# A change to a kernel

A Trainium2 kernel in Tile for eight cores. Each change is traced through the code before it is run; then its result is given, and at the end why.

## The inputs

From the reference program:

~~~python
D_MODEL = 1024
BATCH = 1
SEQ = 256
DEPTH = 1
N_HEADS_ATTN = 8
HEAD_DIM = 64
ATTN_WIDTH = N_HEADS_ATTN * HEAD_DIM
MOBA_BLOCK = 256
MOBA_TOPK = 3
Q_CHUNK = 32
ROPE_THETA = 500000.0
ROT_DIM = HEAD_DIM // 4
CONV_WIDTH = 512
CONV_K = 3
N_BRANCH = 2
IN_COLS = 3 * ATTN_WIDTH + 3 * CONV_WIDTH + N_BRANCH * D_MODEL
N_GROUPS = 4
EXPERTS_PER_GROUP = 8
N_EXPERTS = N_GROUPS * EXPERTS_PER_GROUP
TOPK_IN_GROUP = 2
D_EXPERT = 512
MOE_BLOCK = 128
N_MOD = 6
EPS = 1e-6
kernel_name = "hybrid_moba_shortconv_hmoe_block"
_drawn_inputs = setup_float32
def setup_float32(seed: int = 0) -> dict:
    key = jax.random.key(0)
    ks = jax.random.split(key, 24)
    L, D = DEPTH, D_MODEL
    f32 = jnp.float32
    nrm = lambda k, shape, s: jax.random.normal(k, shape, f32) * s
    return {
        "x": nrm(ks[0], (BATCH, SEQ, D), 1.0),
        "c": nrm(ks[1], (BATCH, D), 1.0),
        "w_ada": nrm(ks[2], (L, D, N_MOD * D), 0.5 * D ** -0.5),
        "b_ada": nrm(ks[3], (L, N_MOD * D), 0.02),
        "g_norm1": 1.0 + nrm(ks[4], (L, D), 0.02),
        "g_norm2": 1.0 + nrm(ks[5], (L, D), 0.02),
        "w_in": nrm(ks[6], (L, D, IN_COLS), D ** -0.5),
        "g_q": 1.0 + nrm(ks[7], (L, HEAD_DIM), 0.02),
        "g_k": 1.0 + nrm(ks[8], (L, HEAD_DIM), 0.02),
        "conv_w": nrm(ks[9], (L, CONV_K, CONV_WIDTH), CONV_K ** -0.5),
        "conv_b": nrm(ks[10], (L, CONV_WIDTH), 0.02),
        "w_pa": nrm(ks[11], (L, ATTN_WIDTH, D), ATTN_WIDTH ** -0.5),
        "w_pb": nrm(ks[12], (L, CONV_WIDTH, D), CONV_WIDTH ** -0.5),
        "w_o": nrm(ks[13], (L, D, D), D ** -0.5),
        "w_rg": nrm(ks[14], (L, D, N_GROUPS), D ** -0.5),
        "b_rg": nrm(ks[15], (L, N_GROUPS), 0.01),
        "w_re": nrm(ks[16], (L, D, N_EXPERTS), D ** -0.5),
        "b_re": nrm(ks[17], (L, N_EXPERTS), 0.01),
        "w1": nrm(ks[18], (L, N_EXPERTS, D, D_EXPERT), D ** -0.5),
        "w3": nrm(ks[19], (L, N_EXPERTS, D, D_EXPERT), D ** -0.5),
        "w2": nrm(ks[20], (L, N_EXPERTS, D_EXPERT, D), D_EXPERT ** -0.5),
    }
def setup_float32(seed=0):
    import zlib
    import numpy as np
    out = dict(_drawn_inputs(seed))
    spreads = {}
    factors = {'g_norm1': 5.427,
     'g_norm2': 27.151,
     'g_q': 64.0,
     'g_k': 64.0,
     'conv_b': 54.474,
     'b_rg': 200.0,
     'b_re': 64.0}
    for name, (base, spread) in spreads.items():
        noise = np.random.default_rng([zlib.crc32(name.encode()), seed]).standard_normal(out[name].shape)
        drawn = base * np.exp(spread * noise) if base else spread * noise
        out[name] = __import__('jax').numpy.asarray(drawn.astype(out[name].dtype))
    for name, factor in factors.items():
        out[name] = (out[name] * factor).astype(out[name].dtype)
    return out
def setup_inputs():
    return {k: jnp.asarray(v).astype(jnp.bfloat16) for k, v in setup_float32(0).items()}
~~~

## The kernel

This version passes the check below. Parts that the changes do not touch are left out, as marked.

~~~python
import numpy as np
import concourse.bass as bass
import concourse.tile as tile
from concourse import mybir
ALL = ("core_a", "core_b", "hbm")
BF = mybir.dt.bfloat16
F16 = mybir.dt.float16
F32 = mybir.dt.float32
I32 = mybir.dt.int32
AF = mybir.ActivationFunctionType
ALU = mybir.AluOpType
AX = mybir.AxisListType
EPS = 1e-6
CAP = 32
PIECES = ((0, 512), (512, 256), (768, 256))
WIN = 6
ET = mybir.EngineType
ENGINES = (ET.Pool, ET.Activation, ET.PE, ET.DVE, ET.SP)
GROUPS = [list(range(8))]
def input_shard_spec():
    return {
        "w_ada": (None, None, ALL),
# ... lines 23 to 33 left out
    }
def _const_tables():
    p = np.arange(128)
    pos = np.arange(256, dtype=np.float32)
    inv = (np.float32(500000.0) ** (-np.arange(0, 16, 2, dtype=np.float32) / np.float32(16))).astype(np.float32)
    ang = pos[:, None] * inv[None, :]
    cos, sin = np.cos(ang).astype(np.float32), np.sin(ang).astype(np.float32)
    both = np.concatenate([a.reshape(2, 128, 8).transpose(1, 0, 2).reshape(128, 16) for a in (cos, sin)], axis=1)
    return np.ascontiguousarray(both.astype(np.float32))
def kernel(tc, ins, outs):
# ... lines 44 to 49 left out
    with (tc.sbuf_pool(name="sb", bufs=1) as sb, tc.psum_pool(name="ps", bufs=4) as ps,
          tc.psum_pool(name="ph", bufs=4) as ph):
        def T(shape, dt, name):
            return sb.tile(shape, dt, name=name)
        early = tc.sbuf_pool(name="early", bufs=1)
        early_p = early.__enter__()
        def TE(shape, dt, name):
            return early_p.tile(shape, dt, name=name)
        def P(shape, dt, name):
            return ps.tile(shape, dt, name=name, tag="bank")
        def PH(shape, dt, name):
            return ph.tile(shape, dt, name=name, tag="hold")
        class Ordered:
            def __init__(self, engine):
                self.engine = engine
            def __getattr__(self, name):
                f = getattr(self.engine, name)
                def call(*args, **kwargs):
                    i = f(*args, **kwargs)
                    self.last = tc.keep_in_program_order(i)
                    return i
                return call
        sp = Ordered(nc.sync)
        dma = sp.dma_start
        vec = Ordered(nc.vector)
# ... lines 75 to 77 left out
        mm = pe.matmul
        tr = pe.transpose
        def after(i, j):
            tc.add_manual_dep(i.ins, j.ins.name,
                              mybir.DependencyInfo(mybir.DependencyClass.Sync, mybir.DependencyReason.DATA),
                              reason="order of loads")
        def mask(m, bits):
            vec.tensor_scalar(m.bitcast(I32), m.bitcast(I32), bits, None, op0=ALU.bitwise_and)
        act.preload_act_table_set("natural_log_exp_and_others")
# ... lines 87 to 91 left out
        win = TE([128, 8, 640], BF, "win")
        win_v = ins["w_in"][0].rearrange("(k p) c -> p k c", p=128)
        grow = T([1, 128], BF, "grow")
        crow = T([4, 64], BF, "crow")
        con = T([128, table.shape[1]], F32, "con")
        wro = T([128, 36], BF, "wro")
        wr = T([128, 8, 36], BF, "wr")
        def load_win64(j):
            return dma(out=win[:, :, 64 * j:64 * j + 64], in_=win_v[:, :, bass.ds(pid * 64 + 512 * j, 64)])
        def load_wada(i):
            return dma(out=wada[:, 2 * i:2 * i + 2, :], in_=wada_v[:, 2 * i:2 * i + 2, :])
        dma(out=xt[:, 0, :], in_=ins["x"][0, 0:128, :])
        dma(out=rows[0:8, :], in_=ins["c"][0].rearrange("(k p) -> k p", p=128))
        dma(out=xt[:, 1, :], in_=ins["x"][0, 128:256, :])
        dma(out=rows[8:14, :], in_=ins["b_ada"][0].rearrange("(k p) -> k p", p=128))
        load_wada(0)
        dma(out=rowsg[0:8, :], in_=ins["g_norm1"][0].rearrange("(k p) -> k p", p=128))
        load_wada(1)
        dma(out=rowsg[8:16, :], in_=ins["g_norm2"][0].rearrange("(k p) -> k p", p=128))
        load_wada(2)
        load_wada(3)
        dma(out=grow[:, 0:64], in_=ins["g_q"][0:1, :])
        dma(out=grow[:, 64:128], in_=ins["g_k"][0:1, :])
        for j in (1, 0, 2, 3):
            load_win64(j)
        dma(out=wro[:, 0:4], in_=ins["w_rg"][0])
        dma(out=wro[:, 4:36], in_=ins["w_re"][0])
        dma(out=crow[0:3, :], in_=ins["conv_w"][0])
        dma(out=crow[3:4, :], in_=ins["conv_b"][0:1, :])
        identf = T([128, 128], F32, "identf")
        identb = T([128, 128], BF, "identb")
# ... lines 123 to 131 left out
        pool.memset(trib[:], 0.0)
        pool.affine_select(out=trib[:], in_=trib[:], compare_op=ALU.is_ge, fill=-1e30, base=0,
                           pattern=[[-1, 128]], channel_multiplier=1)
        UO = T([128, 256], BF, "UO")
        pool.memset(UO[:], 1.0)
        pool.affine_select(out=UO[:, 0:128], in_=UO[:, 0:128], compare_op=ALU.is_ge, fill=0.0, base=0,
                           pattern=[[1, 128]], channel_multiplier=-1)
        onesb = T([128, 128], BF, "onesb")
        pool.memset(onesb[:], 1.0)
        onesf = T([128, 32], F32, "onesf")
        pool.memset(onesf[:], 1.0)
        epsc = T([128, 1], F32, "epsc")
        pool.memset(epsc[:], EPS)
        X = T([32, 32, 32], BF, "X")
        pool.tensor_copy(X[:], identf[0:32, 0:32].unsqueeze(2).to_broadcast([32, 32, 32]))
        u = T([128, 258], F32, "u")
        pool.memset(u[0:64, 0:2], 0.0)
        Wc = T([128, 8, 256], BF, "Wc")
        st = T([128, 6], F32, "st")
        pool.memset(st[:], 0.0)
        kc = T([128, 6], F32, "kc")
        for i, v in enumerate((1.04 * 512, 1.04 * 256, 1.04, 4.16, 1.0, 1.0)):
            pool.memset(kc[:, i:i + 1], v)
        SM = T([6, 8], F32, "SM")
        mod_s = T([128, 6], F32, "mod_s")
        mod = T([128, 8, 6], F32, "mod")
        yab = T([64, 8, 256], F16, "yab")
        YAB = T([128, 8, 256], F16, "YAB")
        YA = YAB[0:64]
        PP = T([128, 4, 8, 128], F16, "PP")
        part = [PP[:, i] for i in range(2)]
        PR = [PP[:, 2 + i] for i in range(2)]
        FR = [T([128, 8, 128], F32, "FR%d" % i) for i in range(2)]
# ... lines 165 to 167 left out
        H2 = T([128, 2, 1024], BF, "H2")
        CW = T([128, 2, 36], F32, "CW")
        X1S = T([128, 2, 128], BF, "X1S")
        NP = range(len(PIECES))
        ys = [T([128, w], BF, "ys%d" % n) for n, (_, w) in enumerate(PIECES)]
        YR = [T([128, 8, w // 8], BF, "YR%d" % n) for n, (_, w) in enumerate(PIECES)]
        os_ = [T([128, 2, w // 8], BF, "os%d" % n) for n, (_, w) in enumerate(PIECES)]
        OA = [T([128, 2, 8, w // 8], BF, "OA%d" % n) for n, (_, w) in enumerate(PIECES)]
        L = slice(0, 64)
        with tc.collective(replica_groups=GROUPS,
                           shared_outs=[t[:] for t in (mod, wr, H2, CW, X1S, *FR, *YR, *OA)] + [YA, SM[:], *PR],
                           sems=16) as cc:
            s_mod, s_w, s_s, s_a, s_p0, s_p1, s_h, s_c, s_x, s_y0, s_y1, s_y2, s_o0, s_o1, s_o2, s_f = cc.sems
            bc = cc.remote_dma_broadcast_einops
            colp = P([128, 14], BF, "colp")
            tr(colp[:], rows[:], identb[0:14, 0:14])
            cols = T([128, 30], F32, "cols")
            vec.tensor_copy(cols[:, 0:14], colp[:])
            th = T([128, 8], F32, "th")
            act.activation(th[:], cols[:, 0:8], AF.Exp, scale=-1.0)
            vec.tensor_scalar(th[:], th[:], 1.0, None, op0=ALU.add)
            vec.reciprocal(th[:], th[:])
# ... lines 190 to 200 left out
            modp = P([128, 6], F32, "modp")
            def modp_mm(k):
                for i in range(6):
                    m = mm(modp[:, i:i + 1], lhsT=wada[:, k, 128 * i:128 * i + 128], rhs=sc[:, k:k + 1],
                           start=(k == 0 and i == 0), stop=(k == 7), skip_group_check=True)
                return m
            def x_tr(t):
                for k in range(8):
                    tr(tp[k // 4][:, k % 4, 128 * t:128 * t + 128], xn[:, t, 128 * k:128 * k + 128], identh[:])
# ... lines 210 to 219 left out
            vec.tensor_add(mod_s[:], modp[:], cols[:, 8:14])
            i1 = bc(mod[:], mod_s[:], remote_sem=s_mod, repeat="R p f -> S p R f")
            iw = bc(wr[:], wro[:], remote_sem=s_w, repeat="R p f -> S p R f")
            after(dma(out=con[:], in_=con_d[:]), gate)
            for j in (5, 4):
                load_win64(j)
            wp = T([64, 8, 256], BF, "wp")
            with tc.If(branch < 4) as cmp:
                nc.sync.dma_start(out=wp[:], in_=ins["w_pa"][0].rearrange("(r p) c -> p r c", p=64))
            with cmp.Else():
                nc.sync.dma_start(out=wp[:], in_=ins["w_pb"][0].rearrange("(r p) c -> p r c", p=64))
            wo = T([128, 2, 8, 128], BF, "wo")
            dma(out=wo[:], in_=ins["w_o"][0].rearrange("(b p) (k c) -> p b k c", p=128, c=128))
            last = [dma(out=win[:, 4 * i:4 * i + 4, 384:640],
                        in_=win_v[:, 4 * i:4 * i + 4, bass.ds(pid * 256 + 3072, 256)]) for i in range(2)]
            brow = T([1, 36], BF, "brow")
            dma(out=brow[:, 0:4], in_=ins["b_rg"][0:1, :])
            dma(out=brow[:, 4:36], in_=ins["b_re"][0:1, :])
            def wload(out_, in_):
                i = dma(out=out_, in_=in_)
                if len(last) >= WIN:
                    after(i, last[-WIN])
                last.append(i)
# ... lines 243 to 264 left out
            xoT = T([128, 8, 32], F32, "xoT")
            act.copy(xoT[:], xoT_p[:])
            colg = P([128, 16], BF, "colg")
            tr(colg[:], rowsg[:], identb[0:16, 0:16])
            vec.tensor_copy(cols[:, 14:30], colg[:])
            grp = P([128, 128], F32, "grp")
            mm(grp[:], lhsT=onesb[0:1, :], rhs=grow[:], start=True, stop=True)
            grb = T([128, 2, 64], F32, "grb")
            act.copy(grb[:], grp[:].rearrange("p (a d) -> p a d", a=2))
            cc.wait_inc(s_mod, i1, acquire=[mod[:]])
            modf = mod[:].rearrange("p r f -> p (r f)")
            A1 = T([128, 8], F32, "A1")
            vec.scalar_tensor_tensor(A1[:], modf[:, 8:16], 1.0, cols[:, 14:22], op0=ALU.add, op1=ALU.mult)
            hT = TE([128, 8, 256], F16, "hT")
            KO = (0, 4, 1, 5, 2, 6, 3, 7)
            for k in KO:
                if k >= 4:
                    act.activation(hT[:, k, :], tp[k // 4][:, k % 4, :], AF.Identity, scale=A1[:, k:k + 1], bias=modf[:, k:k + 1])
                else:
                    vec.tensor_scalar(hT[:, k, :], tp[k // 4][:, k % 4, :], A1[:, k:k + 1], modf[:, k:k + 1],
                                      op0=ALU.mult, op1=ALU.add)
            vec.tensor_reduce(st[:, 4:5], modf[:, 16:24], axis=AX.X, op=ALU.max, apply_absolute_value=True)
            pool.tensor_mul(st[:, 4:5], st[:, 4:5], st[:, 4:5])
            A2 = T([128, 8], F32, "A2")
            vec.scalar_tensor_tensor(A2[:], modf[:, 32:40], 1.0, cols[:, 22:30], op0=ALU.add, op1=ALU.mult)
            qkvp = P([128, 2, 192], F32, "qkvp")
            for k in KO:
                for t in range(2):
                    mm(qkvp[:, t, :], lhsT=hT[:, k, 128 * t:128 * t + 128], rhs=win[:, k, 0:192],
                       start=(k == 0 and t == 0), stop=(k == 7), skip_group_check=True)
            cvx = PH([128, 2, 256], F32, "cvx")
            cvb = PH([128, 256], F32, "cvb")
            for k in range(8):
                for (a_, j) in ((0, 0), (1, 2)):
                    mm(cvx[L, a_, :], lhsT=win[:, k, 192 + 64 * j:256 + 64 * j], rhs=hT[:, k, :],
                       start=(k == 0 and a_ == 0), stop=(k == 7), skip_group_check=True)
            for k in range(8):
                mm(cvb[L], lhsT=win[:, k, 256:320], rhs=hT[:, k, :], start=(k == 0), stop=(k == 7))
            ccp = P([128, 4], BF, "ccp")
            tr(ccp[L, :], crow[:], identb[0:4, 0:4])
            gram = P([128, 2, 128], F32, "gram")
            for c2 in range(2):
                for r in range(8):
                    w = wp[:, r, 128 * c2:128 * c2 + 128]
                    mm(gram[:, 0, :], lhsT=w, rhs=w, start=(c2 == 0 and r == 0), stop=(c2 == 1 and r == 7), skip_group_check=True)
            for c2 in range(2):
                for k in range(8):
                    mm(gram[:, 1, :], lhsT=wo[:, c2, k, :], rhs=wo[:, c2, k, :], start=False, stop=(c2 == 1 and k == 7), skip_group_check=True)
            qk_ps = qkvp[:, :, 0:128].rearrange("p t (a d) -> p t a d", a=2)
            sq = T([128, 2, 2, 64], F32, "sq")
            act.activation(sq[:], qk_ps, AF.Square)
            qg = T([128, 2, 2, 64], F32, "qg")
            vec.tensor_mul(qg[:], qk_ps, grb[:].unsqueeze(1).to_broadcast([128, 2, 2, 64]))
            qss = T([128, 4], F32, "qss")
            vec.tensor_reduce(qss[:], sq[:].rearrange("p t a d -> p (t a) d"), axis=AX.X, op=ALU.add)
            scratch = Wc[:].rearrange("p a b -> p (a b)")[:, 0:256]
            sqs = T([64, 4], F32, "sqs")
            act.activation(scratch[:, 0:128].rearrange("p (t d) -> p t d", t=2), qkvp[:, :, 128:192], AF.Square, accum_out=st[:, 2:3])
            act.activation(scratch[L], cvx[L, 0, :], AF.Square, accum_out=sqs[:, 0:1])
            rq = T([128, 2, 2], F32, "rq")
            rqf = rq[:].rearrange("p t a -> p (t a)")
            act.activation(rqf, qss[:], AF.Ln, scale=1.0 / 64, bias=epsc[:])
            act.activation(rqf, rqf, AF.Exp, scale=-0.5)
            q16 = qg[:].rearrange("p t a d -> p (t a) d")[:, :, 0:16].rearrange("p f (h d) -> p f h d", h=2)
            ra = T([128, 4, 2, 8], F32, "ra")
            rb = T([128, 4, 2, 8], F32, "rb")
            c4v = c4.rearrange("p (f d) -> p f d", f=4).unsqueeze(2).to_broadcast([128, 4, 2, 8])
            s4v = s4.rearrange("p (f d) -> p f d", f=4).unsqueeze(2).to_broadcast([128, 4, 2, 8])
            vec.tensor_mul(ra[:], q16, c4v)
# ... lines 334 to 336 left out
            kr = T([128, 2, 64], F32, "kr")
            vec.tensor_mul(kr[:], qg[:, :, 1, :], rq[:, :, 1:2].to_broadcast([128, 2, 64]))
            rq8 = T([128, 2], F32, "rq8")
            vec.tensor_scalar(rq8[:], rq[:, :, 0], 0.125, None, op0=ALU.mult)
            act.activation(scratch[L], cvx[L, 1, :], AF.Square, accum_out=sqs[:, 1:2])
            act.activation(scratch[L], cvb[L], AF.Square, accum_out=sqs[:, 2:3])
            cc4 = T([128, 4], F32, "cc4")
            vec.tensor_copy(cc4[L], ccp[L])
            vec.tensor_reduce(st[:, 0:2], gram[:], axis=AX.X, op=ALU.max)
            c24 = T([64, 4], F32, "c24")
            pool.tensor_mul(c24[:], cc4[L], cc4[L])
            pool.tensor_add(c24[:, 0:1], c24[:, 0:1], c24[:, 1:2])
            pool.tensor_add(c24[:, 0:1], c24[:, 0:1], c24[:, 2:3])
            pool.tensor_mul(sqs[:, 3:4], sqs[:, 0:1], sqs[:, 1:2])
            pool.tensor_mul(sqs[:, 3:4], sqs[:, 3:4], c24[:, 0:1])
            pool.tensor_add(sqs[:, 3:4], sqs[:, 3:4], c24[:, 3:4])
            pool.tensor_mul(st[L, 3:4], sqs[:, 3:4], sqs[:, 2:3])
            xbs = T([128, 256], F32, "xbs")
            act.copy(xbs[L], cvx[L, 0, :])
            qT_p = P([64, 256], F32, "qT_p")
            kT_p = P([64, 256], F32, "kT_p")
            for t in range(2):
                tr(qT_p[:, 128 * t:128 * t + 128], qg[:, t, 0, :], identf[:])
            for t in range(2):
                tr(kT_p[:, 128 * t:128 * t + 128], kr[:, t, :], identf[:])
            qT = T([64, 256], F32, "qT")
            kT = T([64, 256], F32, "kT")
            act.copy(qT[:], qT_p[:])
            vec.tensor_copy(kT[:], kT_p[:])
            stp = P([6, 128], F32, "stp")
            tr(stp[:], st[:], identf[:])
            smx = T([6, 1], F32, "smx")
            vec.tensor_reduce(smx[:], stp[:], axis=AX.X, op=ALU.max)
            ism = bc(SM[:], smx[:], remote_sem=s_s, repeat="R p f -> S p (R f)")
            scp = P([128, 3, 128], F32, "scp")
            mm(scp[:, 0, :], lhsT=identb[:], rhs=trib[:], start=True, stop=False, skip_group_check=True)
            mm(scp[:, 2, :], lhsT=identb[:], rhs=trib[:], start=False, stop=False, skip_group_check=True)
            mm(scp[:, 0, :], lhsT=qT[:, 0:128], rhs=kT[:, 0:128], start=False, stop=True, skip_group_check=True)
            mm(scp[:, 1:3, :], lhsT=qT[:, 128:256], rhs=kT[:], start=False, stop=True, skip_group_check=True)
            y0 = T([128, 256], F32, "y0")
            vec.tensor_mul(u[L, 2:258], cvx[L, 1, :], xbs[L])
            gtp = PH([128, 2, 256], F32, "gtp")
            for j in (1, 0):
                for k in range(8):
                    mm(gtp[:, j, :], lhsT=win[:, k, 384 + 128 * j:512 + 128 * j], rhs=hT[:, k, :],
                       start=(k == 0 and j == 1), stop=(k == 7), skip_group_check=True)
            cc.wait_inc(s_s, ism, acquire=[SM[:]])
            gmx = T([6, 1], F32, "gmx")
            gm_ = P([128, 6], F32, "gm_")
            early.__exit__(None, None, None)
            late = tc.sbuf_pool(name="late", bufs=1, reuse_waits="tile")
            late_p = late.__enter__()
            W2 = late_p.tile([128, 4, 4, 1024], BF, name="W2")
# ... lines 390 to 404 left out
            pn = T([128, 3, 128], BF, "pn")
            act.activation(pex[:, 0, :], scp[:, 0, :], AF.Exp, scale=rq8[:, 0:1], bias=nmx[:, 0:1], accum_out=den[:, 0:1])
            act.activation(pex[:, 1:3, :], scp[:, 1:3, :], AF.Exp, scale=rq8[:, 1:2], bias=nmx[:, 1:2], accum_out=den[:, 1:2])
            vec.tensor_scalar(y0[L], u[L, 2:258], cc4[L, 2:3], cc4[L, 3:4], op0=ALU.mult, op1=ALU.add)
            vec.scalar_tensor_tensor(y0[L], u[L, 1:257], cc4[L, 1:2], y0[L], op0=ALU.mult, op1=ALU.add)
            vec.scalar_tensor_tensor(y0[L], u[L, 0:256], cc4[L, 0:1], y0[L], op0=ALU.mult, op1=ALU.add)
            vec.reciprocal(den[:], den[:])
            vec.tensor_scalar(pn[:, 0, :], pex[:, 0, :], den[:, 0:1], None, op0=ALU.mult)
            vec.tensor_scalar(pn[:, 1:3, :], pex[:, 1:3, :], den[:, 1:2], None, op0=ALU.mult)
            vec.tensor_reduce(gmx[:], SM[:], axis=AX.X, op=ALU.max)
            mm(gm_[:], lhsT=gmx[:].to_broadcast([6, 128]), rhs=identf[0:6, 0:6], start=True, stop=True)
            gmb = T([128, 6], F32, "gmb")
            sb2 = T([128, 3], F32, "sb2")
            rb2 = T([128, 3], F32, "rb2")
            rys = T([128, 1], F32, "rys")
            pT_p = P([128, 3, 128], BF, "pT_p")
            for b in range(3):
                tr(pT_p[:, b, :], pn[:, b, :], identb[:])
            pT = T([128, 3, 128], BF, "pT")
            vec.tensor_mul(gmb[:], gm_[:], kc[:])
            vec.tensor_add(sb2[:, 0:1], gmb[:, 2:3], gmb[:, 3:4])
            vec.tensor_mul(sb2[:, 1:2], sb2[:, 0:1], gmb[:, 0:1])
            vec.tensor_scalar(sb2[:, 2:3], sb2[:, 1:2], gmb[:, 1:2], gmb[:, 4:5], op0=ALU.mult, op1=ALU.mult)
            vec.tensor_scalar(sb2[:], sb2[:], 1e-30, None, op0=ALU.max)
            vec.tensor_scalar(sb2[:].bitcast(I32), sb2[:].bitcast(I32), 1, 0x7F800000, op0=ALU.logical_shift_right,
                              op1=ALU.bitwise_and)
            vec.reciprocal(rb2[:], sb2[:])
            vec.tensor_scalar(rys[:], rb2[:, 0:1], 2.0 ** -49, None, op0=ALU.mult)
            vec.tensor_copy(pT[:], pT_p[:])
            vec.scalar_tensor_tensor(yab[:, 4], y0[L], rys[L], cvb[L], op0=ALU.mult, op1=ALU.mult)
            act.copy(yab[:, 5], yab[:, 4])
            pool.tensor_copy(yab[:, 6:8], yab[:, 4:5].to_broadcast([64, 2, 256]))
            for i in range(2):
                yap = P([64, 256], F32, "yap")
                mm(yap[:, 0:128], lhsT=vsb[:, 0, :], rhs=pT[:, 0, :], start=True, stop=True)
                mm(yap[:, 128:256], lhsT=vsb[:, 0, :], rhs=pT[:, 1, :], start=True, stop=False)
                mm(yap[:, 128:256], lhsT=vsb[:, 1, :], rhs=pT[:, 2, :], start=False, stop=True)
                yap2 = yap[:].unsqueeze(1).to_broadcast([64, 2, 256])
                if i == 0:
                    act.activation(yab[:, 0:2], yap2, AF.Copy, scale=rys[L])
                else:
                    vec.tensor_scalar(yab[:, 2:4], yap2, rys[L], None, op0=ALU.mult)
            ia = bc(YA, yab[:], remote_sem=s_a, rearrange="R p S f -> S p R f")
            gt = T([128, 2, 256], F32, "gt")
            for j in (1, 0):
                act.activation(gt[:, j], gtp[:, j], AF.Exp, scale=-1.0)
                act.activation(gt[:, j], gt[:, j], AF.Ln, bias=onesf[:, 0:1])
                act.activation(gt[:, j], gt[:, j], AF.Exp, scale=-1.0)
            wrf = T([128, 8, 36], F32, "wrf")
            cc.wait_inc(s_w, iw, acquire=[wr[:]])
            vec.tensor_copy(wrf[:], wr[:])
            browf = T([1, 36], F32, "browf")
            vec.tensor_copy(browf[:], brow[:])
            shb = T([128, 8, 32], F32, "shb")
            vec.tensor_copy(shb[:], modf[:, 24:32].unsqueeze(2).to_broadcast([128, 8, 32]))
            lbp = P([32, 36], F32, "lbp")
            for k in range(8):
                mm(lbp[:], lhsT=shb[:, k, :], rhs=wrf[:, k, :], start=(k == 0), stop=False)
            mm(lbp[:], lhsT=onesf[0:1, :], rhs=browf[:], start=False, stop=True)
            lb = T([32, 36], F32, "lb")
            act.copy(lb[:], lbp[:])
            gs = T([128, 8], F32, "gs")
            rsm = T([128, 1], F32, "rsm")
            xsc = T([128, 1], F32, "xsc")
            vec.tensor_mul(rsm[:], rb2[:, 1:2], sb2[:, 0:1])
            vec.tensor_scalar(gs[:], modf[:, 16:24], sb2[:, 1:2], rb2[:, 2:3], op0=ALU.mult, op1=ALU.mult)
            vec.tensor_scalar(xsc[:], sb2[:, 2:3], 2.0 ** 49, None, op0=ALU.mult)
            cc.wait_inc(s_a, ia, acquire=[YA])
            pa = P([128, 2, 256], F32, "pa")
            m16 = T([128, 2, 256], F16, "m16")
            for c2 in range(2):
                for r in range(8):
                    mm(pa[:, c2, :], lhsT=wp[:, r, 128 * c2:128 * c2 + 128], rhs=YA[:, r, :], start=(r == 0), stop=(r == 7))
                vec.scalar_tensor_tensor(m16[:, c2], pa[:, c2], rsm[:], gt[:, c2], op0=ALU.mult, op1=ALU.mult)
            pps = [PH([128, 2, 256], F32, "pp%d" % g) for g in range(4)]
            for c2 in range(2):
                for k in range(8):
                    mm(pps[k // 2][:, k % 2, :], lhsT=wo[:, c2, k, :], rhs=m16[:, c2], start=(c2 == 0 and k % 2 == 0),
                       stop=(c2 == 1), skip_group_check=True)
            ip = []
            for k in range(8):
# ... lines 486 to 514 left out
            for g in range(2):
                cc.wait_inc((s_p0, s_p1)[g], ip[g], acquire=[PR[g]])
                K = slice(4 * g, 4 * g + 4)
                r4 = T([128, 4, 128], F32, "r4_%d" % g)
# ... lines 519 to 563 left out
            act.copy(x1v[:, :, 64:128].rearrange("p s (a d) -> p s a d", a=2),
                     x1p[:, 512:1024].rearrange("p (a s d) -> p s a d", a=2, s=8))
            cc.wait_inc(s_c, ic, acquire=[CW[:]])
            mask = T([128, 2, 32], BF, "mask")
            vec.tensor_tensor(mask[:], CW[:, :, 0:32], CW[:, :, 33:34].to_broadcast([128, 2, 32]), op=ALU.is_ge)
# ... lines 569 to 600 left out
            vec.tensor_mul(pmT[:], pTp[:], mT[:])
            cc.wait_inc(s_h, ih, acquire=[H2[:]])
            xg = T([128, 8, 128], BF, "xg")
            xgp = [PH([128, 4, 128], F32, "xgp%d" % g) for g in range(2)]
# ... lines 605 to 612 left out
            for i in loads:
                if i.ins.engine in before:
                    tc.add_manual_dep(i.ins, before[i.ins.engine].ins.name,
# ... lines 616 to 650 left out
            sl = late_p.tile([128, 512], F32, name="sl")
# ... lines 652 to 655 left out
            for f2 in range(2):
                F = slice(256 * f2, 256 * f2 + 256)
# ... lines 658 to 667 left out
            s_y, s_o = (s_y0, s_y1, s_y2), (s_o0, s_o1, s_o2)
            def down(n, behind=None):
                c0, w = PIECES[n]
                yp = PH([128, w], F32, "yp%d" % n)
                for f in range(4):
                    for e in range(4):
                        mm(yp[32 * e:32 * e + 32, :], lhsT=hidT[:, f, 32 * e:32 * e + 32],
                           rhs=W2[:, e, f, c0:c0 + w], start=(f == 0), stop=(f == 3))
                vec.tensor_mul(ys[n][:], yp[:], g2r[:, c0:c0 + w])
                if behind is not None:
                    after(pool.tensor_copy(ys[n][:, 0:1], ys[n][:, 0:1]), behind)
                iy[n] = bc(YR[n][:], ys[n][:].rearrange("p (s d) -> p s d", s=8), remote_sem=s_y[n],
                           rearrange="R p S f -> S p R f")
            def combine(n):
                c0, w = PIECES[n]
                cc.wait_inc(s_y[n], iy[n], acquire=[YR[n][:]])
                io = 0
                for h in range(2):
# ... lines 686 to 689 left out
                    io += bc(OA[n][:, h], os_[n][:, h], remote_sem=s_o[n], repeat="R p f -> S p R f")
                cc.wait_inc(s_o[n], io, acquire=[OA[n][:]])
                dma(out=out[0, :, c0:c0 + w].rearrange("(h p) d -> p h d", h=2),
                    in_=OA[n][:].rearrange("p h r d -> p h (r d)"))
            down(0, last[-5])
            for h in range(2):
                ix += bc(X1S[:, h, :], x1t[hq[h], :], remote_sem=s_x, rearrange="R p (S d) -> S (R p) d")
            cc.wait_inc(s_x, ix, acquire=[X1S[:]])
            with tc.If(over > CAP):
                ov = T([128, 2, 4], F32, "ov")
                vec.scalar_tensor_tensor(ov[:], posm[:, :, bass.ds(pid * 4, 4)], float(CAP), exo[:], op0=ALU.is_gt, op1=ALU.mult)
                Hn = H2
                HT = YAB[:].rearrange("p a b -> p (a b)")[:, 0:2048].bitcast(BF).rearrange("p (k t) -> p k t", k=8)
# ... lines 703 to 739 left out
                for h in range(2):
# ... lines 741 to 743 left out
                    fi += bc(FR[h][:], part[:, h], remote_sem=s_f, rearrange="R p S f -> S p R f")
                cc.wait_inc(s_f, fi, acquire=[FR[0][:], FR[1][:]])
                for h in range(2):
                    for r in range(1, 8):
# ... lines 748 to 756 left out
~~~

## The check

Each version is built for the chip and then run in the instruction-level simulator with its race detector on. The run must end, and the outputs must be finite and agree with the reference within bounds. A version can fail by a data race, a semaphore race, a deadlock, NaN or inf, wrong values, a read of memory that it has not written, or a refusal by the build. The simulator fills memory that was never written with NaN and refuses most reads of bytes that still belong to an earlier tile. Tile gives a tile its slot at its first write; tiles of one tag take their slots in the order in which the code first writes them, while other ready work may be reordered; a deadlock over slots is found when the kernel is built. The race detector takes semaphore waits and drains, with what follows from them, as order. Queue order serves between TensorE's matmuls and transposes, except in the row-tile case below; on another engine it does not order a compute instruction's write after an earlier compute instruction's read, whatever the distance. It also counts as data races, when nothing orders them, two engines on one PSUM bank and 32-partition quadrant, reads included; two matmuls from different row tiles of one tiling mode into one bank and quadrant; and two Pool instructions in which different Q7 cores both read or both write the same 16 partitions, the cores being counted from each operand's start partition. A wait on an engine's compute instruction covers its earlier compute instructions. Most reads of SBUF or PSUM bytes last written under another tensor's name are refused, padding included.

## Change 1, to the kernel above

~~~diff
--- before.py
+++ after.py
@@ -138,8 +138,9 @@
                            pattern=[[1, 128]], channel_multiplier=-1)
         onesb = T([128, 128], BF, "onesb")
         pool.memset(onesb[:], 1.0)
-        onesf = T([128, 32], F32, "onesf")
-        pool.memset(onesf[:], 1.0)
+        onesf128 = T([128, 128], F32, "onesf128")
+        pool.memset(onesf128[:], 1.0)
+        onesf = onesf128[:, 0:32]
         epsc = T([128, 1], F32, "epsc")
         pool.memset(epsc[:], EPS)
         X = T([32, 32, 32], BF, "X")
@@ -147,12 +148,12 @@
         u = T([128, 258], F32, "u")
         pool.memset(u[0:64, 0:2], 0.0)
         Wc = T([128, 8, 256], BF, "Wc")
-        st = T([128, 6], F32, "st")
-        pool.memset(st[:], 0.0)
-        kc = T([128, 6], F32, "kc")
-        for i, v in enumerate((1.04 * 512, 1.04 * 256, 1.04, 4.16, 1.0, 1.0)):
-            pool.memset(kc[:, i:i + 1], v)
-        SM = T([6, 8], F32, "SM")
+        st = T([128, 1], F32, "st")
+        gst = T([128, 2], F32, "gst")
+        tiny = T([128, 1], F32, "tiny")
+        pool.memset(tiny[:], 1e-30)
+        SM = T([1, 8], F32, "SM")
+        SG = T([2, 8], F32, "SG")
         mod_s = T([128, 6], F32, "mod_s")
         mod = T([128, 8, 6], F32, "mod")
         yab = T([64, 8, 256], F16, "yab")
@@ -175,9 +176,9 @@
         OA = [T([128, 2, 8, w // 8], BF, "OA%d" % n) for n, (_, w) in enumerate(PIECES)]
         L = slice(0, 64)
         with tc.collective(replica_groups=GROUPS,
-                           shared_outs=[t[:] for t in (mod, wr, H2, CW, X1S, *FR, *YR, *OA)] + [YA, SM[:], *PR],
-                           sems=16) as cc:
-            s_mod, s_w, s_s, s_a, s_p0, s_p1, s_h, s_c, s_x, s_y0, s_y1, s_y2, s_o0, s_o1, s_o2, s_f = cc.sems
+                           shared_outs=[t[:] for t in (mod, wr, H2, CW, X1S, *FR, *YR, *OA)] + [YA, SM[:], SG[:], *PR],
+                           sems=17) as cc:
+            s_mod, s_w, s_s, s_g, s_a, s_p0, s_p1, s_h, s_c, s_x, s_y0, s_y1, s_y2, s_o0, s_o1, s_o2, s_f = cc.sems
             bc = cc.remote_dma_broadcast_einops
             colp = P([128, 14], BF, "colp")
             tr(colp[:], rows[:], identb[0:14, 0:14])
@@ -225,9 +226,9 @@
                 load_win64(j)
             wp = T([64, 8, 256], BF, "wp")
             with tc.If(branch < 4) as cmp:
-                nc.sync.dma_start(out=wp[:], in_=ins["w_pa"][0].rearrange("(r p) c -> p r c", p=64))
+                dma(out=wp[:], in_=ins["w_pa"][0].rearrange("(r p) c -> p r c", p=64))
             with cmp.Else():
-                nc.sync.dma_start(out=wp[:], in_=ins["w_pb"][0].rearrange("(r p) c -> p r c", p=64))
+                dma(out=wp[:], in_=ins["w_pb"][0].rearrange("(r p) c -> p r c", p=64))
             wo = T([128, 2, 8, 128], BF, "wo")
             dma(out=wo[:], in_=ins["w_o"][0].rearrange("(b p) (k c) -> p b k c", p=128, c=128))
             last = [dma(out=win[:, 4 * i:4 * i + 4, 384:640],
@@ -271,6 +272,15 @@
             mm(grp[:], lhsT=onesb[0:1, :], rhs=grow[:], start=True, stop=True)
             grb = T([128, 2, 64], F32, "grb")
             act.copy(grb[:], grp[:].rearrange("p (a d) -> p a d", a=2))
+            ccp = P([128, 4], BF, "ccp")
+            tr(ccp[L, :], crow[:], identb[0:4, 0:4])
+            cc4 = T([128, 4], F32, "cc4")
+            vec.tensor_copy(cc4[L], ccp[L])
+            c24 = T([64, 4], F32, "c24")
+            pool.tensor_mul(c24[:], cc4[L], cc4[L])
+            pool.tensor_add(c24[:, 0:1], c24[:, 0:1], c24[:, 1:2])
+            pool.tensor_add(c24[:, 0:1], c24[:, 0:1], c24[:, 2:3])
+            pool.tensor_scalar(c24[:], c24[:], 4.16, None, op0=ALU.mult)
             cc.wait_inc(s_mod, i1, acquire=[mod[:]])
             modf = mod[:].rearrange("p r f -> p (r f)")
             A1 = T([128, 8], F32, "A1")
@@ -283,8 +293,6 @@
                 else:
                     vec.tensor_scalar(hT[:, k, :], tp[k // 4][:, k % 4, :], A1[:, k:k + 1], modf[:, k:k + 1],
                                       op0=ALU.mult, op1=ALU.add)
-            vec.tensor_reduce(st[:, 4:5], modf[:, 16:24], axis=AX.X, op=ALU.max, apply_absolute_value=True)
-            pool.tensor_mul(st[:, 4:5], st[:, 4:5], st[:, 4:5])
             A2 = T([128, 8], F32, "A2")
             vec.scalar_tensor_tensor(A2[:], modf[:, 32:40], 1.0, cols[:, 22:30], op0=ALU.add, op1=ALU.mult)
             qkvp = P([128, 2, 192], F32, "qkvp")
@@ -298,18 +306,6 @@
                 for (a_, j) in ((0, 0), (1, 2)):
                     mm(cvx[L, a_, :], lhsT=win[:, k, 192 + 64 * j:256 + 64 * j], rhs=hT[:, k, :],
                        start=(k == 0 and a_ == 0), stop=(k == 7), skip_group_check=True)
-            for k in range(8):
-                mm(cvb[L], lhsT=win[:, k, 256:320], rhs=hT[:, k, :], start=(k == 0), stop=(k == 7))
-            ccp = P([128, 4], BF, "ccp")
-            tr(ccp[L, :], crow[:], identb[0:4, 0:4])
-            gram = P([128, 2, 128], F32, "gram")
-            for c2 in range(2):
-                for r in range(8):
-                    w = wp[:, r, 128 * c2:128 * c2 + 128]
-                    mm(gram[:, 0, :], lhsT=w, rhs=w, start=(c2 == 0 and r == 0), stop=(c2 == 1 and r == 7), skip_group_check=True)
-            for c2 in range(2):
-                for k in range(8):
-                    mm(gram[:, 1, :], lhsT=wo[:, c2, k, :], rhs=wo[:, c2, k, :], start=False, stop=(c2 == 1 and k == 7), skip_group_check=True)
             qk_ps = qkvp[:, :, 0:128].rearrange("p t (a d) -> p t a d", a=2)
             sq = T([128, 2, 2, 64], F32, "sq")
             act.activation(sq[:], qk_ps, AF.Square)
@@ -319,8 +315,7 @@
             vec.tensor_reduce(qss[:], sq[:].rearrange("p t a d -> p (t a) d"), axis=AX.X, op=ALU.add)
             scratch = Wc[:].rearrange("p a b -> p (a b)")[:, 0:256]
             sqs = T([64, 4], F32, "sqs")
-            act.activation(scratch[:, 0:128].rearrange("p (t d) -> p t d", t=2), qkvp[:, :, 128:192], AF.Square, accum_out=st[:, 2:3])
-            act.activation(scratch[L], cvx[L, 0, :], AF.Square, accum_out=sqs[:, 0:1])
+            act.activation(scratch[:, 0:128].rearrange("p (t d) -> p t d", t=2), qkvp[:, :, 128:192], AF.Square, scale=1.02, accum_out=st[:])
             rq = T([128, 2, 2], F32, "rq")
             rqf = rq[:].rearrange("p t a -> p (t a)")
             act.activation(rqf, qss[:], AF.Ln, scale=1.0 / 64, bias=epsc[:])
@@ -338,19 +333,6 @@
             vec.tensor_mul(kr[:], qg[:, :, 1, :], rq[:, :, 1:2].to_broadcast([128, 2, 64]))
             rq8 = T([128, 2], F32, "rq8")
             vec.tensor_scalar(rq8[:], rq[:, :, 0], 0.125, None, op0=ALU.mult)
-            act.activation(scratch[L], cvx[L, 1, :], AF.Square, accum_out=sqs[:, 1:2])
-            act.activation(scratch[L], cvb[L], AF.Square, accum_out=sqs[:, 2:3])
-            cc4 = T([128, 4], F32, "cc4")
-            vec.tensor_copy(cc4[L], ccp[L])
-            vec.tensor_reduce(st[:, 0:2], gram[:], axis=AX.X, op=ALU.max)
-            c24 = T([64, 4], F32, "c24")
-            pool.tensor_mul(c24[:], cc4[L], cc4[L])
-            pool.tensor_add(c24[:, 0:1], c24[:, 0:1], c24[:, 1:2])
-            pool.tensor_add(c24[:, 0:1], c24[:, 0:1], c24[:, 2:3])
-            pool.tensor_mul(sqs[:, 3:4], sqs[:, 0:1], sqs[:, 1:2])
-            pool.tensor_mul(sqs[:, 3:4], sqs[:, 3:4], c24[:, 0:1])
-            pool.tensor_add(sqs[:, 3:4], sqs[:, 3:4], c24[:, 3:4])
-            pool.tensor_mul(st[L, 3:4], sqs[:, 3:4], sqs[:, 2:3])
             xbs = T([128, 256], F32, "xbs")
             act.copy(xbs[L], cvx[L, 0, :])
             qT_p = P([64, 256], F32, "qT_p")
@@ -359,15 +341,20 @@
                 tr(qT_p[:, 128 * t:128 * t + 128], qg[:, t, 0, :], identf[:])
             for t in range(2):
                 tr(kT_p[:, 128 * t:128 * t + 128], kr[:, t, :], identf[:])
+            for k in range(8):
+                mm(cvb[L], lhsT=win[:, k, 256:320], rhs=hT[:, k, :], start=(k == 0), stop=(k == 7))
             qT = T([64, 256], F32, "qT")
             kT = T([64, 256], F32, "kT")
             act.copy(qT[:], qT_p[:])
+            for i in range(2):
+                act.activation(scratch[L], cvx[L, i, :], AF.Square, accum_out=sqs[:, i:i + 1])
+            act.activation(scratch[L], cvb[L], AF.Square, accum_out=sqs[:, 2:3])
+            pool.tensor_mul(sqs[:, 3:4], sqs[:, 0:1], sqs[:, 1:2])
+            pool.tensor_mul(sqs[:, 3:4], sqs[:, 3:4], c24[:, 0:1])
+            pool.tensor_add(sqs[:, 3:4], sqs[:, 3:4], c24[:, 3:4])
+            pool.tensor_mul(sqs[:, 3:4], sqs[:, 3:4], sqs[:, 2:3])
+            pool.tensor_add(st[L], st[L], sqs[:, 3:4])
             vec.tensor_copy(kT[:], kT_p[:])
-            stp = P([6, 128], F32, "stp")
-            tr(stp[:], st[:], identf[:])
-            smx = T([6, 1], F32, "smx")
-            vec.tensor_reduce(smx[:], stp[:], axis=AX.X, op=ALU.max)
-            ism = bc(SM[:], smx[:], remote_sem=s_s, repeat="R p f -> S p (R f)")
             scp = P([128, 3, 128], F32, "scp")
             mm(scp[:, 0, :], lhsT=identb[:], rhs=trib[:], start=True, stop=False, skip_group_check=True)
             mm(scp[:, 2, :], lhsT=identb[:], rhs=trib[:], start=False, stop=False, skip_group_check=True)
@@ -375,14 +362,23 @@
             mm(scp[:, 1:3, :], lhsT=qT[:, 128:256], rhs=kT[:], start=False, stop=True, skip_group_check=True)
             y0 = T([128, 256], F32, "y0")
             vec.tensor_mul(u[L, 2:258], cvx[L, 1, :], xbs[L])
-            gtp = PH([128, 2, 256], F32, "gtp")
-            for j in (1, 0):
+            stp = P([1, 128], F32, "stp")
+            tr(stp[:], st[:], identf[:])
+            gtp_ = PH([128, 2, 256], F32, "gtp")
+            gtp = [gtp_[:, j] for j in range(2)]
+            def gate_mm(j):
                 for k in range(8):
-                    mm(gtp[:, j, :], lhsT=win[:, k, 384 + 128 * j:512 + 128 * j], rhs=hT[:, k, :],
-                       start=(k == 0 and j == 1), stop=(k == 7), skip_group_check=True)
-            cc.wait_inc(s_s, ism, acquire=[SM[:]])
-            gmx = T([6, 1], F32, "gmx")
-            gm_ = P([128, 6], F32, "gm_")
+                    mm(gtp[j], lhsT=win[:, k, 384 + 128 * j:512 + 128 * j], rhs=hT[:, k, :], start=(k == 0), stop=(k == 7))
+            gate_mm(0)
+            gate_mm(1)
+            gram = P([128, 2, 128], F32, "gram")
+            for c2 in range(2):
+                for r in range(8):
+                    w = wp[:, r, 128 * c2:128 * c2 + 128]
+                    mm(gram[:, 0, :], lhsT=w, rhs=w, start=(c2 == 0 and r == 0), stop=(c2 == 1 and r == 7), skip_group_check=True)
+            for c2 in range(2):
+                for k in range(8):
+                    mm(gram[:, 1, :], lhsT=wo[:, c2, k, :], rhs=wo[:, c2, k, :], start=False, stop=(c2 == 1 and k == 7), skip_group_check=True)
             early.__exit__(None, None, None)
             late = tc.sbuf_pool(name="late", bufs=1, reuse_waits="tile")
             late_p = late.__enter__()
@@ -406,48 +402,50 @@
             act.activation(pex[:, 0, :], scp[:, 0, :], AF.Exp, scale=rq8[:, 0:1], bias=nmx[:, 0:1], accum_out=den[:, 0:1])
             act.activation(pex[:, 1:3, :], scp[:, 1:3, :], AF.Exp, scale=rq8[:, 1:2], bias=nmx[:, 1:2], accum_out=den[:, 1:2])
             vec.tensor_scalar(y0[L], u[L, 2:258], cc4[L, 2:3], cc4[L, 3:4], op0=ALU.mult, op1=ALU.add)
+            smx = T([1, 1], F32, "smx")
+            vec.tensor_reduce(smx[:], stp[:], axis=AX.X, op=ALU.max)
+            ism = bc(SM[:], smx[:], remote_sem=s_s, repeat="R p f -> S p (R f)")
             vec.scalar_tensor_tensor(y0[L], u[L, 1:257], cc4[L, 1:2], y0[L], op0=ALU.mult, op1=ALU.add)
             vec.scalar_tensor_tensor(y0[L], u[L, 0:256], cc4[L, 0:1], y0[L], op0=ALU.mult, op1=ALU.add)
             vec.reciprocal(den[:], den[:])
             vec.tensor_scalar(pn[:, 0, :], pex[:, 0, :], den[:, 0:1], None, op0=ALU.mult)
             vec.tensor_scalar(pn[:, 1:3, :], pex[:, 1:3, :], den[:, 1:2], None, op0=ALU.mult)
-            vec.tensor_reduce(gmx[:], SM[:], axis=AX.X, op=ALU.max)
-            mm(gm_[:], lhsT=gmx[:].to_broadcast([6, 128]), rhs=identf[0:6, 0:6], start=True, stop=True)
-            gmb = T([128, 6], F32, "gmb")
-            sb2 = T([128, 3], F32, "sb2")
-            rb2 = T([128, 3], F32, "rb2")
-            rys = T([128, 1], F32, "rys")
+            vec.tensor_reduce(gst[:], gram[:], axis=AX.X, op=ALU.max)
             pT_p = P([128, 3, 128], BF, "pT_p")
             for b in range(3):
                 tr(pT_p[:, b, :], pn[:, b, :], identb[:])
             pT = T([128, 3, 128], BF, "pT")
-            vec.tensor_mul(gmb[:], gm_[:], kc[:])
-            vec.tensor_add(sb2[:, 0:1], gmb[:, 2:3], gmb[:, 3:4])
-            vec.tensor_mul(sb2[:, 1:2], sb2[:, 0:1], gmb[:, 0:1])
-            vec.tensor_scalar(sb2[:, 2:3], sb2[:, 1:2], gmb[:, 1:2], gmb[:, 4:5], op0=ALU.mult, op1=ALU.mult)
-            vec.tensor_scalar(sb2[:], sb2[:], 1e-30, None, op0=ALU.max)
-            vec.tensor_scalar(sb2[:].bitcast(I32), sb2[:].bitcast(I32), 1, 0x7F800000, op0=ALU.logical_shift_right,
-                              op1=ALU.bitwise_and)
-            vec.reciprocal(rb2[:], sb2[:])
-            vec.tensor_scalar(rys[:], rb2[:, 0:1], 2.0 ** -49, None, op0=ALU.mult)
             vec.tensor_copy(pT[:], pT_p[:])
-            vec.scalar_tensor_tensor(yab[:, 4], y0[L], rys[L], cvb[L], op0=ALU.mult, op1=ALU.mult)
-            act.copy(yab[:, 5], yab[:, 4])
-            pool.tensor_copy(yab[:, 6:8], yab[:, 4:5].to_broadcast([64, 2, 256]))
+            stg = P([2, 128], F32, "stg")
+            tr(stg[:], gst[:], identf[:])
+            smg = T([2, 1], F32, "smg")
+            vec.tensor_reduce(smg[:], stg[:], axis=AX.X, op=ALU.max)
+            isg = bc(SG[:], smg[:], remote_sem=s_g, repeat="R p f -> S p (R f)")
+            cc.wait_inc(s_s, ism, acquire=[SM[:]])
+            yb = T([64, 256], F32, "yb")
+            vec.tensor_mul(yb[:], y0[L], cvb[L])
+            gmx = T([1, 1], F32, "gmx")
+            vec.tensor_reduce(gmx[:], SM[:], axis=AX.X, op=ALU.max)
+            yaps = []
             for i in range(2):
                 yap = P([64, 256], F32, "yap")
                 mm(yap[:, 0:128], lhsT=vsb[:, 0, :], rhs=pT[:, 0, :], start=True, stop=True)
                 mm(yap[:, 128:256], lhsT=vsb[:, 0, :], rhs=pT[:, 1, :], start=True, stop=False)
                 mm(yap[:, 128:256], lhsT=vsb[:, 1, :], rhs=pT[:, 2, :], start=False, stop=True)
-                yap2 = yap[:].unsqueeze(1).to_broadcast([64, 2, 256])
-                if i == 0:
-                    act.activation(yab[:, 0:2], yap2, AF.Copy, scale=rys[L])
-                else:
-                    vec.tensor_scalar(yab[:, 2:4], yap2, rys[L], None, op0=ALU.mult)
+                yaps.append(yap[:].unsqueeze(1).to_broadcast([64, 2, 256]))
+            gm_ = P([128, 1], F32, "gm_")
+            mm(gm_[:], lhsT=onesf128[0:1, :], rhs=gmx[:], start=True, stop=True)
+            rys = T([128, 1], F32, "rys")
+            act.activation(rys[:], gm_[:], AF.Ln, scale=2.0 ** -30, bias=tiny[:])
+            act.activation(rys[:], rys[:], AF.Exp, scale=-0.5)
+            act.activation(yab[:, 0:2], yaps[0], AF.Copy, scale=rys[L])
+            vec.tensor_scalar(yab[:, 4], yb[:], rys[L], None, op0=ALU.mult)
+            vec.tensor_scalar(yab[:, 2:4], yaps[1], rys[L], None, op0=ALU.mult)
+            pool.tensor_scalar(yab[:, 5:8], yb[:].unsqueeze(1).to_broadcast([64, 3, 256]), rys[L], None, op0=ALU.mult)
             ia = bc(YA, yab[:], remote_sem=s_a, rearrange="R p S f -> S p R f")
             gt = T([128, 2, 256], F32, "gt")
             for j in (1, 0):
-                act.activation(gt[:, j], gtp[:, j], AF.Exp, scale=-1.0)
+                act.activation(gt[:, j], gtp[j], AF.Exp, scale=-1.0)
                 act.activation(gt[:, j], gt[:, j], AF.Ln, bias=onesf[:, 0:1])
                 act.activation(gt[:, j], gt[:, j], AF.Exp, scale=-1.0)
             wrf = T([128, 8, 36], F32, "wrf")
@@ -463,19 +461,38 @@
             mm(lbp[:], lhsT=onesf[0:1, :], rhs=browf[:], start=False, stop=True)
             lb = T([32, 36], F32, "lb")
             act.copy(lb[:], lbp[:])
+            gmod = T([128, 1], F32, "gmod")
+            vec.tensor_reduce(gmod[:], modf[:, 16:24], axis=AX.X, op=ALU.max, apply_absolute_value=True)
+            gmT = P([1, 128], F32, "gmT")
+            tr(gmT[:], gmod[:], identf[:])
+            gmx2 = T([1, 2], F32, "gmx2")
+            vec.tensor_reduce(gmx2[:, 0:1], gmT[:], axis=AX.X, op=ALU.max)
+            gmb = P([128, 4], F32, "gmb")
+            mm(gmb[:, 2:3], lhsT=onesf128[0:1, :], rhs=gmx2[:, 0:1], start=True, stop=True)
+            cc.wait_inc(s_g, isg, acquire=[SG[:]])
+            gmg = T([2, 1], F32, "gmg")
+            vec.tensor_reduce(gmg[:], SG[:], axis=AX.X, op=ALU.max)
+            mm(gmb[:, 0:2], lhsT=gmg[:].to_broadcast([2, 128]), rhs=identf[0:2, 0:2], start=True, stop=True)
+            r3 = T([128, 3], F32, "r3")
+            act.activation(r3[:, 0:1], gmb[:, 0:1], AF.Ln, scale=1.04 * 512, bias=tiny[:])
+            act.activation(r3[:, 1:2], gmb[:, 1:2], AF.Ln, scale=1.04 * 256, bias=tiny[:])
+            act.activation(r3[:, 0:2], r3[:, 0:2], AF.Exp, scale=-0.5)
+            vec.tensor_scalar(r3[:, 2:3], gmb[:, 2:3], 1e-30, None, op0=ALU.max)
+            vec.reciprocal(r3[:, 2:3], r3[:, 2:3])
+            rsm = r3[:, 0:1]
             gs = T([128, 8], F32, "gs")
-            rsm = T([128, 1], F32, "rsm")
+            vec.tensor_scalar(gs[:], modf[:, 16:24], r3[:, 1:2], r3[:, 2:3], op0=ALU.mult, op1=ALU.mult)
             xsc = T([128, 1], F32, "xsc")
-            vec.tensor_mul(rsm[:], rb2[:, 1:2], sb2[:, 0:1])
-            vec.tensor_scalar(gs[:], modf[:, 16:24], sb2[:, 1:2], rb2[:, 2:3], op0=ALU.mult, op1=ALU.mult)
-            vec.tensor_scalar(xsc[:], sb2[:, 2:3], 2.0 ** 49, None, op0=ALU.mult)
+            vec.tensor_mul(xsc[:], rys[:], r3[:, 0:1])
+            vec.tensor_scalar(xsc[:], xsc[:], r3[:, 1:2], r3[:, 2:3], op0=ALU.mult, op1=ALU.mult)
+            vec.reciprocal(xsc[:], xsc[:])
             cc.wait_inc(s_a, ia, acquire=[YA])
             pa = P([128, 2, 256], F32, "pa")
             m16 = T([128, 2, 256], F16, "m16")
             for c2 in range(2):
                 for r in range(8):
                     mm(pa[:, c2, :], lhsT=wp[:, r, 128 * c2:128 * c2 + 128], rhs=YA[:, r, :], start=(r == 0), stop=(r == 7))
-                vec.scalar_tensor_tensor(m16[:, c2], pa[:, c2], rsm[:], gt[:, c2], op0=ALU.mult, op1=ALU.mult)
+                vec.scalar_tensor_tensor(m16[:, c2], pa[:, c2], rsm, gt[:, c2], op0=ALU.mult, op1=ALU.mult)
             pps = [PH([128, 2, 256], F32, "pp%d" % g) for g in range(4)]
             for c2 in range(2):
                 for k in range(8):
~~~

### Trace

**Step 1. The diff in order.**
- `onesf` becomes the slice `onesf128[:, 0:32]` of a [128,128] F32 tile.
- `st` shrinks to [128,1] and loses its memset. `gst` [128,2], `tiny` and `SG` [2,8] are new; `SM` is [1,8]; `kc` goes.
- `sems` goes 16 to 17, adding `s_g`; `SG[:]` joins `shared_outs`.
- The `wp` loads inside If/Else go through `dma`.
- `ccp`, `cc4`, `c24` move before the `s_mod` wait, and `c24` is scaled by 4.16.
- The `cvb` matmuls move after `kT_p`; `gram` moves after the gates; the squares move after `qT`.
- The gates run j=0 then 1, each with its own start.
- `stp` is [1,128]. New bank tiles are `stg`, `gmT`, `gmb`; `gm_` is [128,1].
- The power-of-two scales become Ln/Exp scales: `rys`, `r3`, `rsm`, `gs`, `xsc`.

**Step 2. Is every byte of the small tiles written before it is read?** `st` was zeroed because only rows L of column 3 were written. Now `accum_out=st[:]` writes all 128 rows before `pool.tensor_add(st[L], st[L], sqs[:, 3:4])`. `gst` is written whole by the reduce of `gram` [128,2,128]. `sqs` columns 0 and 1 come from the loop `i` in 0,1, column 2 from `cvb`, column 3 from Pool. `c24[:, 3:4]` is conv_b squared times 4.16, since the whole tile is scaled. `r3` gets 0:1 and 1:2 from Ln and 2:3 from `max`. `gmb` column 3 is never written, and never read either. `tiny` is a memset. No read precedes its writer.

**Step 3. Bank slots, four in `ps`.** Printed first writes from the projection on run: `grp, ccp, qkvp, qT_p, kT_p, scp, stp, gram, pT_p, stg, yap0, yap1, gm_, lbp, gmT, gmb, pa`. Each waits for the tile four places earlier.
- `stp` waits for `qkvp`, whose printed readers are `sq`, `qg` and the v square, all written earlier. The `vsb` copy is in a left-out part; it needs `qkvp` itself.
- `gram` waits for `qT_p`, freed by `act.copy(qT[:], qT_p[:])`.
- `pT_p` waits for `kT_p`, freed by its copy; `stg` waits for `scp`, freed by the two `pex` activations.
- `yap0` waits for `stp`, freed by the `smx` reduce; `yap1` waits for `gram`, freed by the `gst` reduce.
- `gm_` waits for `pT_p`, freed by the `pT` copy, which precedes `gmx` on Vector.
- `lbp` waits for `stg`; `gmT` for `yap0` (the activation into `yab[:, 0:2]`); `gmb` for `yap1`; `pa` for `gm_` (the Ln into `rys`).

Both `yap` tiles are now held across the `gm_` matmul. Live there are `stg`, `yap0`, `yap1`, `gm_`: four, which fits. Left-out lines 390 to 404 could name another bank tile; they are not part of the change.

**Step 4. Do the engine orders close a cycle with these slots?** Tensor: `pT`, `stg`, both `yap`, `gm_`. Vector: `smx`, the `y0` lines, `pn`, `gst`, `pT`, `smg`, then `yb` and `gmx`. The transpose into `stg` needs `gst`, which is ahead of the `pT` copy. `gmx` needs `SM`, and each core sends `ism` before any wait on it. `rys` needs `gm_`, and the three engines' `yab` writes need only `rys` and their sources. The `s_g` wait comes after `isg` on every core. No back edge appears.

**Step 5. Hold banks.** Written order is `cvx`, `cvb`, `gtp_`, as before, so rotation is unchanged. In `gtp_`, j=0 runs k=0..7 to completion, then j=1 starts. The PSUM page of the Trainium skill says `first_mm` clears bits, not data, over the bank. The finished j=0 sums therefore stay and j=1 overwrites its own columns. In `gmb`, column 2 is finished before the second start on 0:2, so the same rule keeps it. The `gram` group keeps its single start on c2=0, r=0.

**Step 6. Could two engines meet in one bank?** `gmb` is read by Scalar (columns 0, 1) and by Vector (column 2), and `cvx` and `cvb` by Scalar and Vector. These are accesses within one tile, and Tile serializes a same-bank pair of two engines. `gmb` matmuls have K=1 and K=2, both starting at partition 0, hence the same row position.

**Step 7. Pool and operand legality.** Pool's new operands (`c24`, `st[L]`, `sqs`, `yb`, `rys[L]`, `yab`) all start at partition 0 and lie in SBUF, so core k sees the same partitions each time. `yb` exists because `cvb` is in PSUM: Vector forms `y0*cvb` with one PSUM input, and Pool reads the SBUF copy. Two-tensor Vector operations start in one quadrant. `gs` has two F32 pointer scalars. `yab` slices 0:2, 2:4, 4 and 5:8 cover all eight. On the changed lines Scalar uses only Ln, Exp, Square and Copy; the first two share the preloaded set.

**Step 8. Are the scales right?** Let G be the global `st` maximum. `rys = (2^-30 G)^-0.5 = 2^15/sqrt(G)`. A row of `st` holds 1.0404 times the squared v norms, plus the convolution bound 4.16(s0·s1·w²+b²)·s2. So both branches stay below about 32767, under F16's 65504. With conv inputs near 5, s0 and s1 are near 6400 and G near 1e12, so `rys` is about 0.03 and v near 0.15: normal F16.
`rsm` bounds `pa` by Cauchy over 512 terms; `r3[:, 1:2]` does so over 256; `r3[:, 2:3]` is 1/max|mod|. Then `xsc` is the reciprocal of `rys·rsm·r3_1·r3_2`, built from the same stored values that scaled the data, so table error cancels. Every core derives them from the same broadcasts. `gmb[:, 0:2]` is gmg times identity, column j = gmg[j]. No mismatch.

**Step 9. Early pool, DMA, space.** `hT` and `win` are last read by `gate_mm(1)`, before `early.__exit__`; `gram` reads `wp` and `wo` from `sb`. Does `dma` inside If/Else break ordering? Other `Ordered` calls already run in a conditional, such as the `vec` call under `tc.If(over > CAP)`; for Else the builder's treatment is not visible. Growth is 384 bytes for `onesf128`, 1024 for `yb` and some small tiles; the total cannot be formed. Seventeen collective semaphores are few against the 256 on the core, of which some are reserved.

**Step 10. Weighing.** No fault followed from the printed lines. The riskiest new access is `gm_` while both `yap` tiles are held; `vec.tensor_copy(pT[:], pT_p[:])` ahead of `gmx` closes it. Residual doubt lies in `dma` under Else and in unseen bank tiles. The forecast is a pass.

Verdict before the run: it passes the check (chance of passing: 77 in 100).

### Result

The version passed the check.

## Why change 1 passed

A near version deadlocked:

~~~text
concourse.bass_interp.DeadlockException: Deadlock detected!
Tile gm__666 (needed by I-667, InstMatmult from kernel.py::68) is waiting for a slot of tag 'bank' of pool 'ps' (bufs=4); all of that tag's slots are held by gtp0_533, gtp1_534, yap_658, yap_662.
If the tiles on a line above must be live at the same time, raise bufs= for their tag or give some of them another tag.
Core 0, ins I-669, InstActivation from kernel.py::68 deadlocked waiting for instruction I-667, InstMatmult from kernel.py::68 to complete in instruction I-669
Core 0, ins I-670, InstActivation from kernel.py::68 deadlocked waiting for instruction I-669, InstActivation from kernel.py::68 to complete in instruction I-670
[cut]
~~~

From that version to this one:

~~~diff
--- before.py
+++ after.py
@@ -342,4 +342,6 @@
             for t in range(2):
                 tr(kT_p[:, 128 * t:128 * t + 128], kr[:, t, :], identf[:])
+            for k in range(8):
+                mm(cvb[L], lhsT=win[:, k, 256:320], rhs=hT[:, k, :], start=(k == 0), stop=(k == 7))
             qT = T([64, 256], F32, "qT")
             kT = T([64, 256], F32, "kT")
@@ -354,6 +356,4 @@
             pool.tensor_add(st[L], st[L], sqs[:, 3:4])
             vec.tensor_copy(kT[:], kT_p[:])
-            for k in range(8):
-                mm(cvb[L], lhsT=win[:, k, 256:320], rhs=hT[:, k, :], start=(k == 0), stop=(k == 7))
             scp = P([128, 3, 128], F32, "scp")
             mm(scp[:, 0, :], lhsT=identb[:], rhs=trib[:], start=True, stop=False, skip_group_check=True)
@@ -365,8 +365,9 @@
             stp = P([1, 128], F32, "stp")
             tr(stp[:], st[:], identf[:])
-            gtp = [P([128, 256], F32, "gtp%d" % j) for j in range(2)]
+            gtp_ = PH([128, 2, 256], F32, "gtp")
+            gtp = [gtp_[:, j] for j in range(2)]
             def gate_mm(j):
                 for k in range(8):
-                    mm(gtp[j][:], lhsT=win[:, k, 384 + 128 * j:512 + 128 * j], rhs=hT[:, k, :], start=(k == 0), stop=(k == 7))
+                    mm(gtp[j], lhsT=win[:, k, 384 + 128 * j:512 + 128 * j], rhs=hT[:, k, :], start=(k == 0), stop=(k == 7))
             gate_mm(0)
             gate_mm(1)
@@ -445,5 +446,5 @@
             gt = T([128, 2, 256], F32, "gt")
             for j in (1, 0):
-                act.activation(gt[:, j], gtp[j][:], AF.Exp, scale=-1.0)
+                act.activation(gt[:, j], gtp[j], AF.Exp, scale=-1.0)
                 act.activation(gt[:, j], gt[:, j], AF.Ln, bias=onesf[:, 0:1])
                 act.activation(gt[:, j], gt[:, j], AF.Exp, scale=-1.0)
~~~

The easiest place to break is the slot for `gm_`. Both `yap` tiles now stay live until `rys` exists, and `rys` needs the `gm_` matmul, so two of the four 'bank' slots are held across `gm_`.

What keeps this right is `gtp_ = PH([128, 2, 256], F32, "gtp")`, which puts the gate sums under tag 'hold'. The near version made `gtp0` and `gtp1` with `P`, under 'bank'. Their reader, `act.activation(gt[:, j], gtp[j][:], AF.Exp, scale=-1.0)` there, is written after the two `rys` activations and the `yab` copy on Scalar, and the message shows both tiles still held.

So `gtp0`, `gtp1` and two `yap` tiles held all four slots, as the message lists. `gm_` waited for a slot, the `rys` activations (likely I-669 and I-670) waited for matmul I-667, and the reads that would free any slot stood behind them.

Here `gm_` follows `gmx`, and Vector reads `pT_p` and `stg` before `gmx`. Of the printed bank tiles, only the two `yap` need still be live. The four `pp` tiles later take 'hold'; their matmuls need `m16`, whose writer reads `gt`, so `gtp_` has been read by then.

The deciding rule, a tile waiting until one of its tag's `bufs` slots is released, comes from the message.

On a chip. No chip run of this version is shown, and a pass in the simulator leaves that open.

The trace in hindsight. The forecast was right. Steps 3 and 4 decided it: they fixed on `gm_` with both `yap` held, but never followed the late read of `gtp_`, whose tag is the difference that removes this deadlock. The other difference puts the `cvb` matmuls ahead of Scalar's square of `cvb`; `cvb` is under 'hold', so that move frees no 'bank' slot.

Step 3 is false in "Each waits for the tile four places earlier": the near message counts all holders of the tag, and names `gtp0` and `gtp1`, which lie more than four places before `gm_`. It is false again in "Live there are `stg`, `yap0`, `yap1`, `gm_`: four": `smg` reads `stg` before `gmx` on Vector, so the count is three. Step 2 is also wrong that the old `st` was zeroed only for column 3: no printed line but the memset writes its column 5 either. That does not touch the new [128,1] `st`.

The pass settles the doubts about `dma` under Else and unseen bank tiles; both rested on left-out lines or unseen builder behaviour.

To carry over. When a change keeps PSUM tiles live until a value that itself needs a bank of the same tag, list all tiles of that tag whose last read is queued behind that value, and check that a slot remains.
